# A change to a kernel

A Trainium2 kernel in Tile. Each change is traced through the code before it is run; then its result is given, and at the end why.

## The inputs

From the reference program:

~~~python
D_MODEL = 1024
BATCH = 1
SEQ = 1024
DEPTH = 1
NSA_HEADS = 8
NSA_KV_GROUPS = 2
NSA_HPG = NSA_HEADS // NSA_KV_GROUPS
NSA_HEAD_DIM = 64
NSA_WIDTH = NSA_HEADS * NSA_HEAD_DIM
KV_WIDTH = NSA_KV_GROUPS * NSA_HEAD_DIM
CMP_BLOCK = 32
CMP_STRIDE = 16
CMP_HIDDEN = 128
SEL_BLOCK = 64
SEL_TOPK = 16
WINDOW = 512
Q_BLOCK = 128
S5_GROUP = 16
S5_WIDTH = 512
S5_GROUPS = S5_WIDTH // S5_GROUP
S5_STATE = 64
DT_MIN = 1e-3
DT_MAX = 1e-1
D_FF = 2816
CONV_WIDTH = 3
COLS_Q = NSA_WIDTH
COLS_KV = 6 * KV_WIDTH
COLS_NSA_GATE = 3 * NSA_HEADS
COLS_S5 = S5_WIDTH
COLS_MERGE = 2 * D_MODEL
IN_COLS = COLS_Q + COLS_KV + COLS_NSA_GATE + COLS_S5 + COLS_MERGE
LN_EPS = 1e-5
NEG_INF = -1e30
SEL_FORCE = 1e9
kernel_name = 'hybrid_nsa_s5_convffn_deepnorm_adaln'
_first_inputs = setup_inputs
_narrow_inputs = setup_inputs
~~~

The reference program's inputs, by name, type and shape:

~~~text
x: float32 [1, 1024, 1024]
c: float32 [1, 1024]
w_ada: float32 [1, 1024, 6144]
b_ada: float32 [1, 6144]
w_in: float32 [1, 1024, 3864]
pe_ck: float32 [1, 32, 64]
w_ck1: float32 [1, 32, 64, 128]
w_ck2: float32 [1, 128, 64]
pe_cv: float32 [1, 32, 64]
w_cv1: float32 [1, 32, 64, 128]
w_cv2: float32 [1, 128, 64]
w_nsa_out: float32 [1, 512, 1024]
s5_a_re: float32 [1, 32, 64]
s5_a_im: float32 [1, 32, 64]
s5_b_re: float32 [1, 32, 64, 16]
s5_b_im: float32 [1, 32, 64, 16]
s5_c_re: float32 [1, 32, 16, 64]
s5_c_im: float32 [1, 32, 16, 64]
s5_d: float32 [1, 32, 16]
s5_log_dt: float32 [1, 32]
w_s5_glu: float32 [1, 512, 2048]
w_o: float32 [1, 1024, 1024]
ln1_g: float32 [1, 1024]
ln1_b: float32 [1, 1024]
w_up: float32 [1, 1024, 5632]
conv_w: float32 [1, 3, 5632]
conv_b: float32 [1, 5632]
w_down: float32 [1, 2816, 1024]
ln2_g: float32 [1, 1024]
ln2_b: float32 [1, 1024]
~~~

## The kernel

This version passes the check below. Parts that the changes do not touch are left out, as marked.

~~~python
import math
from contextlib import ExitStack
import concourse.bass as bass
import concourse.tile as tile
from concourse import mybir
from concourse._compat import with_exitstack
from concourse.masks import make_identity
F32 = mybir.dt.float32
F32R = mybir.dt.float32r
I32 = mybir.dt.int32
AF = mybir.ActivationFunctionType
OP = mybir.AluOpType
PSUM = bass.MemoryType.PSUM
P = 128
T = 1024
D = 1024
KD = D // P
NT = T // P
# ... lines 19 to 21 left out
DFF = 2816
NF = DFF // P
NEG = -1.0e30
EPS = 1.0e-5
ALPHA = 2.0 ** 0.25
# ... lines 27 to 33 left out
):
    nc = tc.nc
    V, A, G, TE, SP = nc.vector, nc.scalar, nc.gpsimd, nc.tensor, nc.sync
    cst = ctx.enter_context(tc.tile_pool(name="cst", bufs=1))
    sp = ctx.enter_context(tc.tile_pool(name="sp", bufs=1))
    pp = ctx.enter_context(tc.tile_pool(name="pp", bufs=1, space=PSUM))
    dp = ctx.enter_context(tc.tile_pool(name="dp", bufs=1, space=bass.MemoryType.DRAM))
    def ap(t, off, *dims):
        return bass.AP(tensor=t.tensor, offset=t.offset + off, ap=[list(d) for d in dims])
    def At(shape, dt=F32, name="a"):
        return sp.tile(shape, dt, name=name, tag="A", bufs=4)
    def Bt(shape, dt=F32, name="b"):
        return sp.tile(shape, dt, name=name, tag="B", bufs=20)
    def Ct(shape, dt=F32, name="c"):
        return sp.tile(shape, dt, name=name, tag="C", bufs=4)
    def mm(name="mm"):
        return pp.tile([P, 1024], F32, name=name, tag="mm", bufs=2)
    def ps(shape=(P, 512), name="ps"):
        return pp.tile(list(shape), F32, name=name, tag="ps", bufs=4)
    def st(shape, name, bufs=2, dt=F32):
        return sp.tile(shape, dt, name=name, tag=name, bufs=bufs)
    bc = lambda a, shape: a.to_broadcast(list(shape))
    class Stream:
# ... lines 57 to 59 left out
        def add(self, pieces, shape, eng=None, dest=None, raw_only=False, scale=None):
            self.specs.append((pieces, shape, eng, dest, raw_only, scale))
            return len(self.specs) - 1
        def load(self, upto):
            while self.nl < min(upto, len(self.specs)):
                pieces, shape, eng, dest, _, _ = self.specs[self.nl]
# ... lines 66 to 68 left out
                    r = sp.tile([P] + list(shape), F32, name="wr", tag="wr", bufs=3)
# ... lines 70 to 73 left out
        def split(self, upto):
            while self.ns < min(upto, len(self.specs)):
                i = self.ns
                _, shape, eng, dest, raw_only, scale = self.specs[i]
# ... lines 78 to 103 left out
    W = Stream()
    def colw(w, ncols, c0, n, k0=0, nk=8):
        return ap(w, k0 * P * ncols + c0, [ncols, P], [P * ncols, nk], [1, n])
    def mm3(po, wh, wl, rh, rl, start, stop, skip=False):
        TE.matmul(po, wh, rh, start=start, stop=False, skip_group_check=skip)
        TE.matmul(po, wh, rl, start=False, stop=False, skip_group_check=skip)
        TE.matmul(po, wl, rh, start=False, stop=stop, skip_group_check=skip)
    ident = cst.tile([P, P], F32, name="ident")
# ... lines 112 to 153 left out
        elif kind in "cC":
# ... lines 155 to 158 left out
        for _ in range(n_late(kind, n) if (kind, n) != ("n", 1) else 0):
# ... lines 160 to 198 left out
        V.tensor_scalar(v, var, EPS, None, op0=OP.add)
# ... lines 200 to 203 left out
        V.scalar_tensor_tensor(dst, t, 1.5, dst, op0=OP.add, op1=OP.mult)
# ... lines 205 to 215 left out
    mod = cst.tile([P, 4, 8], F32, name="mod")
# ... lines 217 to 237 left out
    for c0 in range(0, NT, 4):
# ... lines 239 to 314 left out
    bias_t = lambda: sp.tile([P, 2176], F32, name="bias", tag="bias", bufs=1)
# ... lines 316 to 330 left out
        for a, src in enumerate((s5_c_re, s5_c_im)):
# ... lines 332 to 376 left out
        V.tensor_scalar(nn, nn, MAGIC, None, op0=OP.subtract)
# ... lines 378 to 383 left out
        V.tensor_scalar(q, nn, 0.25, MAGIC, op0=OP.mult, op1=OP.add)
        V.tensor_scalar(q, q, MAGIC, None, op0=OP.subtract)
        V.scalar_tensor_tensor(q, q, -4.0, nn, op0=OP.mult, op1=OP.add)
        V.tensor_mul(z, q, q)
        V.tensor_scalar(nn, z, 2.5, None, op0=OP.is_gt)
        V.scalar_tensor_tensor(nn, z, 0.5, nn, op0=OP.is_lt, op1=OP.subtract)
        V.scalar_tensor_tensor(q, z, 1.0, q, op0=OP.is_equal, op1=OP.mult)
# ... lines 391 to 394 left out
        V.scalar_tensor_tensor(a1, a1, 1.0, ang, op0=OP.add, op1=OP.mult)
# ... lines 396 to 398 left out
        V.tensor_scalar(a2, a2, 1.0, None, op0=OP.add)
# ... lines 400 to 478 left out
    x1_d = dp.tile([T, D], F32, name="x1_d")
# ... lines 480 to 518 left out
    def s5_steps():
# ... lines 520 to 561 left out
        E = ret.pop()
        for q4 in range(4):
# ... lines 564 to 623 left out
            e0, e1 = E[:, 0], E[:, 1]
# ... lines 625 to 643 left out
            X = Bt([P, 2, 4, P], name="s5X")
# ... lines 645 to 652 left out
            for g2 in range(2):
                pr = slice(64 * g2, 64 * g2 + 64)
                V.tensor_sub(X[0:64, g2, :, N2], r0[pr, 0, :, N1], r0[pr, 1, :, N1])
                V.tensor_add(X[64:128, g2, :, N2], r1[pr, 0, :, N1], r1[pr, 1, :, N1])
                yield 2.3
            r0 = r1 = None
            if q4 < 3:
                yield from S["make_E"](q4 + 1, ret)
                E = ret.pop()
            else:
                yield None
            Y = Bt([P, 8, 2, 4, 16], name="s5Y")
            for sh in range(2):
                py = ps(name="s5py")
                for s2 in range(2):
                    s = 2 * sh + s2
                    o = 256 * s2
                    for g2 in range(2):
                        c0 = slice(o + P * g2, o + P * g2 + P)
                        TE.matmul(py[:, c0], U[:, g2, s], Tt[:, g2, s], start=(s2 == 0 and g2 == 0), stop=False,
                                  skip_group_check=True)
                        TE.matmul(py[:, c0], X[:, g2, s], S["VB"][:, g2, s], start=False, stop=True, skip_group_check=True)
                pyr = py.rearrange("p (s g j h) -> p s g j h", s=2, g=2, j=8)
                for g2 in range(2):
                    for s2 in range(2):
                        A.activation(Y[:, :, g2, 2 * sh + s2], pyr[:, s2, g2], AF.Gelu_apprx_tanh)
            A.dma_start(ap(ys_d, q4 * 1024, [4096, P], [1, 1024]), Y.rearrange("p j g s h -> p (j g s h)"))
            U = Tt = X = Y = py = pyr = None
    S5_US, N_HAND = 6.0, 18
    block, debt = [0], [0.0]
    def s5_block(budget):
        debt[0] = max(debt[0] - budget, -budget)
        while debt[0] < 0:
            t = next(s5, 0)
            if t == 0:
                break
            if t is None:
# ... lines 690 to 694 left out
    def gemmT(p, wh, wl, rh, rl, K):
        for h in range(2):
            if h:
                s5_block(S5_US)
            c0 = slice(512 * h, 512 * h + 512)
            for k in range(K):
                mm3(p[:, c0], wh[:, k], wl[:, k], rh(k)[:, c0], rl(k)[:, c0], k == 0, k == K - 1)
    def late(v, k, hold={}):
# ... lines 703 to 705 left out
        if k < KD - 1:
            return
        acc = hold.pop(v)
# ... lines 709 to 713 left out
        SP.dma_start(br, ap(b_ada, v * D, [0, 1], [1, D]))
        for h in range(2):
            p = ps(name="grow")
            TE.matmul(p[0:1], ones[:, 0:1], acc[:, 512 * h:512 * h + 512], start=True, stop=True)
            V.tensor_add(br[:, 512 * h:512 * h + 512], br[:, 512 * h:512 * h + 512], p[0:1])
        SP.dma_start(gr_d[gi:gi + 1], br)
    sgs = {}
    def z_gate(m):
        wh, wl = W.get(zm_i[m])
# ... lines 723 to 727 left out
        gemmT(sgs[m], wh, wl, hH, hL, KD)
    late_n = [0]
    def late_steps(kind, n):
        for _ in range(n_late(kind, n)):
            late(*lateada[late_n[0]])
            late_n[0] += 1
    def z_out(m):
        sg = Bt([P, 1024], name="sg")
        A.activation(sg, sgs.pop(m), AF.Tanh, scale=0.5)
# ... lines 737 to 740 left out
    def raw_kv(a):
        pe = pe_ck if a == 0 else pe_cv
        per = Bt([32, 2, 64], name="per")
        SP.dma_start(per, ap(pe, 0, [64, 32], [0, 2], [1, 64]))
        wh, wl = W.get(kc_i[a])
        p = mm("kc")
        gemmT(p, wh, wl, hH, hL, KD)
        pt = ps(name="pet")
        TE.transpose(pt[:, 0:32], per.rearrange("p a d -> p (a d)"), ident[0:32, 0:32])
        peT = Bt([P, 32], name="peT")
        V.tensor_copy(peT, pt[:, 0:32])
        R = [Bt([P, 8, 2, 64], name="cR") for _ in range(2)]
        for g in range(2):
            raw = p[64 * g:64 * g + 64].rearrange("p (m r) -> p r m", r=16)
            for par in range(2):
                o = slice(64 * par, 64 * par + 64)
# ... lines 757 to 762 left out
        for ab in range(2):
            for q in range(2):
                t = Bt([P, 4, 2, P], F32R, name="cRs")
                src = R[ab][:, 4 * q:4 * q + 4].rearrange("p r g m -> p r (g m)")
                A.activation(t[:, :, 0], src, AF.Copy)
                V.tensor_sub(t[:, :, 1], src, t[:, :, 0].bitcast(F32))
                Rs[a].append(t)
    ph_ = {}
    def compress_mm(a, ab):
        if ab == 0:
            ph_[a] = ps((P, 256), name="ph")
        w1h, w1l = W.get(ck1_i[a, ab])
# ... lines 775 to 779 left out
    def compress(a):
        compress_mm(a, 1)
        ph = ph_.pop(a)
        w2 = w_ck2 if a == 0 else w_cv2
        w2r = Bt([P, 64], name="w2r")
        SP.dma_start(w2r, ap(w2, 0, [64, P], [1, 64]))
        Rs[a] = None
        hx, hy = Bt([P, 2, P], name="chx"), Bt([P, P], name="chy")
        A.activation(hx[:, 0], ph[:, 128:256], AF.Copy)
        V.tensor_add(hx[:, 0], ph[:, 0:128], hx[:, 0])
        A.activation(hx[:, 1], hx[:, 0], AF.Tanh, scale=0.5)
        V.scalar_tensor_tensor(hy, hx[:, 1], 1.0, hx[:, 0], op0=OP.add, op1=OP.mult)
        V.tensor_scalar(hy, hy, 0.5, None, op0=OP.mult)
        hh, hl = Bt([P, P], F32R, name="chh"), Bt([P, P], F32R, name="chl")
        A.activation(hh, hy, AF.Copy)
        V.tensor_sub(hl, hy, hh.bitcast(F32))
        w2h, w2l = Bt([P, 2, 64], F32R, name="w2h"), Bt([P, 2, 64], F32R, name="w2l")
        for d in range(2):
            A.activation(w2h[:, d], w2r, AF.Copy)
            V.tensor_sub(w2l[:, d], w2r, w2h[:, d].bitcast(F32))
        if a == 0:
            pk = ps((P, P), name="pkc")
            mm3(pk, w2h.rearrange("p a d -> p (a d)"), w2l.rearrange("p a d -> p (a d)"), hh, hl, True, True)
            pk3 = pk.rearrange("p (g n) -> p g n", g=2)
            for g in range(2):
                A.activation(KH[0, g][:, 0:64], pk3[:, g], AF.Copy)
                V.tensor_sub(KL[0, g][:, 0:64], pk3[:, g], KH[0, g][:, 0:64].bitcast(F32))
        else:
            pv = ps((P, P), name="pvc")
            for g in range(2):
                s = slice(64 * g, 64 * g + 64)
                mm3(pv[0:64, s], hh[:, s], hl[:, s], w2h[:, 0], w2l[:, 0], True, True, skip=True)
            pv3 = pv[0:64].rearrange("p (g d) -> p g d", g=2)
            A.activation(vcs[0:64, :, 0:64], pv3, AF.Copy)
            V.tensor_sub(vcs[0:64, :, 64:128], pv3, vcs[0:64, :, 0:64].bitcast(F32))
    Vs = []
    gate = cst.tile([P, NT, 24], F32, name="gate")
    any_c = cst.tile([P, 1], F32, name="any_c")
    G.memset(any_c, 1.0)
    G.affine_select(any_c, any_c, pattern=[[0, 1]], compare_op=OP.is_ge, fill=0.0, base=-31, channel_multiplier=1)
    def values(th):
        Vs.extend(Bt([P, 2, 2, 2, P], F32R, name="Vs") for _ in range(2))
        pn = [ps((P, 280), name="pn") for _ in range(4)]
        for kk, (k0, nk) in enumerate(((0, 3), (3, 3), (6, 2))):
            wh, wl = W.get(nat_i[th, kk])
            for k2 in range(nk):
                k = k0 + k2
                for i4 in range(4):
                    c0 = slice(P * (4 * th + i4), P * (4 * th + i4) + P)
                    TE.matmul(pn[i4], hH(k)[:, c0], wh[:, k2], start=(k == 0), stop=False)
                    TE.matmul(pn[i4], hH(k)[:, c0], wl[:, k2], start=False, stop=False)
                    TE.matmul(pn[i4], hL(k)[:, c0], wh[:, k2], start=False, stop=(k == 7))
        for i4 in range(4):
            i = 4 * th + i4
            v = Vs[i // 2][:, i % 2]
            src = pn[i4][:, 0:256].rearrange("p (s g d) -> p s g d", s=2, g=2)
            A.activation(v[:, :, :, 0:64], src, AF.Copy)
            V.tensor_sub(v[:, :, :, 64:128], src, v[:, :, :, 0:64].bitcast(F32))
            A.activation(gate[:, i], pn[i4][:, 256:280], AF.Tanh, scale=0.5)
        gs = gate[:, 4 * th:4 * th + 4]
        V.tensor_scalar(gs, gs, 0.5, 0.5, op0=OP.mult, op1=OP.add)
        if th == 0:
            V.tensor_scalar(gate[:, 0, 0:24:3], gate[:, 0, 0:24:3], any_c, None, op0=OP.mult)
    KH, KL = {}, {}
    Q = {}
    def keys(b):
        wh, wl = W.get(kq_i["k", b])
        p = mm("kT")
        gemmT(p, wh, wl, hH, hL, KD)
        for g in range(2):
            if b == 0:
                KH[b, g], KL[b, g] = Ct([P, 1088], F32R, name="kh"), Ct([P, 1088], F32R, name="kl")
                kh, kl = KH[b, g][:, 64:], KL[b, g][:, 64:]
            else:
                kh, kl = KH[b, g], KL[b, g] = Bt([P, 1024], F32R, name="kh"), Bt([P, 1024], F32R, name="kl")
            src = p[64 * g:64 * g + 64]
            own, oth = slice(64 * g, 64 * g + 64), slice(64 - 64 * g, 128 - 64 * g)
            A.activation(kh[own], src, AF.Copy)
            A.activation(kh[oth], src, AF.Copy)
            V.tensor_sub(kl[own], src, kh[own].bitcast(F32))
            V.tensor_sub(kl[oth], src, kh[own].bitcast(F32))
    def queries(m):
        wh, wl = W.get(kq_i["q", m])
        p = mm("qT")
        gemmT(p, wh, wl, hH, hL, KD)
        for hh in range(2):
            q = Bt([P, 1024], F32R, name="q")
            own, oth = slice(64 * hh, 64 * hh + 64), slice(64 - 64 * hh, 128 - 64 * hh)
            sc = 0.125 * 2.0 ** (2 * m + hh)
            A.activation(q[own], p[own], AF.Copy, scale=sc)
# ... lines 870 to 872 left out
    with tc.manual_schedule(engines={V.engine, A.engine, G.engine, TE.engine}):
# ... lines 874 to 881 left out
    assert next(s5, 0) == 0
# ... lines 883 to 887 left out
    W.over_raw = False
# ... lines 889 to 894 left out
    G.tensor_scalar(bias0, bias0, 0.5, 1.0, op0=OP.mult, op1=OP.mult)
    sel_ = lambda a, pat, base, cm: G.affine_select(a, a, pattern=pat, compare_op=OP.is_ge, fill=NEG, base=base,
# ... lines 897 to 905 left out
    def stage1(hp, i, res):
# ... lines 907 to 912 left out
        joint = i < NT - 1
        if (hp, i) in EARLY:
            ts = [Bt([P, 1024], name="Pm") for _ in range(i + 1)]
# ... lines 916 to 921 left out
        ng = st([P, 2, 3], "ng", 3)
        dn = st([P, 2, 3], "dn", 3)
        fc = st([P, 2, 3], "fc", 3)
# ... lines 925 to 927 left out
        for ii in range(2):
# ... lines 929 to 931 left out
            def cmp_min(pc):
                V.tensor_tensor_reduce(Pm[ii][:, CC:CC + 64], pc, bt[:, BCM + 64 * i:BCM + 64 * i + 64], scale=sl,
                                       scalar=3.0e38, op0=OP.add, op1=OP.min, accum_out=ng[:, ii, 0:1])
            p = mm("Ss")
            b0, o = (0, 64) if joint else (64, 0)
            for c0 in range(0, ns + o, 512):
                c1 = min(ns + o, c0 + 512)
                TE.matmul(p[:, c0:c1], lq, KC0[:, b0 + c0:b0 + c1], start=True, stop=False)
                TE.matmul(p[:, c0:c1], lq, KC1[:, b0 + c0:b0 + c1], start=False, stop=True)
            V.tensor_tensor_reduce(Pm[ii][:, 0:ns], p[:, o:o + ns], bt[:, 1024 - ns:1024], scale=sl, scalar=3.0e38,
                                   op0=OP.add, op1=OP.min, accum_out=ng[:, ii, 1:2])
            if joint:
                cmp_min(p[:, 0:64])
            yield
            p = mm("Sw")
            for c0 in range(0, nw, 512):
                c1 = min(nw, c0 + 512)
                TE.matmul(p[:, c0:c1], lq, KH[1, g][:, k0 + c0:k0 + c1], start=True, stop=False, skip_group_check=True)
                TE.matmul(p[:, c0:c1], lq, KL[1, g][:, k0 + c0:k0 + c1], start=False, stop=True, skip_group_check=True)
# ... lines 951 to 953 left out
            V.tensor_tensor_reduce(Pm[ii][:, CW:CW + nw], p[:, 0:nw], bt[:, BW + 640 - nw:BW + 640], scale=sl,
                                   scalar=3.0e38, op0=OP.add, op1=OP.min, accum_out=ng[:, ii, 2:3])
# ... lines 956 to 958 left out
            for br, c0, n in rng:
                A.activation(Pm[ii][:, c0:c0 + n], Pm[ii][:, c0:c0 + n], AF.Exp, bias=ng[:, ii, br:br + 1], scale=-1.0,
                             accum_out=dn[:, ii, br:br + 1])
            V.reciprocal(fc[:, ii], dn[:, ii])
# ... lines 963 to 965 left out
            yield
# ... lines 967 to 969 left out
    def stage2(hp, i, res):
# ... lines 971 to 975 left out
        items.append((CC, vcs[:, g]))
        if i % 2 == 0:
            accs[hp] = ps(name="oacc")
        acc = accs[hp]
        a0 = 256 * (i % 2)
        def flush(gr, ptile, first, last):
            nmm = 2 * len(gr)
            n = 0
            for hl in range(2):
                for w, (_, vt) in enumerate(gr):
                    n += 1
                    TE.matmul(acc[:, a0:a0 + 256], vt, ptile[:, hl, 256 * w:256 * w + 256],
                              start=(first and n == 1), stop=(last and n == nmm), skip_group_check=True)
        pend = []
        for gi in range(0, len(items), 2):
            gr = items[gi:gi + 2]
            p = ps(name="pT")
            wt = 256 * len(gr)
            for w, (c0, _) in enumerate(gr):
                for e in range(2):
                    o = 256 * w + P * e
                    TE.transpose(p[:, o:o + P], Pm[e][:, c0:c0 + P], ident)
            pt = Ptr[:, pt_n[0] % 4]
            pt_n[0] += 1
            A.activation(pt[:, 0, 0:wt], p[:, 0:wt], AF.Copy)
            V.tensor_sub(pt[:, 1, 0:wt], p[:, 0:wt], pt[:, 0, 0:wt].bitcast(F32))
            if len(pend) == 2:
                flush(*pend.pop(0), False)
            pend.append((gr, pt, gi == 0))
            yield
        while pend:
            flush(*pend.pop(0), len(pend) == 0)
        if i % 2 == 1:
# ... lines 1009 to 1012 left out
            tmp = sp.tile([64, 512], F32, name="otmp", tag="misc", bufs=2)
            A.activation(tmp, acc[64:128], AF.Copy)
# ... lines 1015 to 1018 left out
        if i == IORD[hp][-1]:
# ... lines 1020 to 1023 left out
            oT.pop((hp, "y"))
            Q[2 * hp] = Q[2 * hp + 1] = None
    def merge(a, na, b, nb):
        da = db = 0
        while da < na or db < nb:
            if db >= nb or (da < na and da * nb <= db * na):
                next(a, None)
                da += 1
            else:
                next(b, None)
                db += 1
        for _ in a:
            pass
        for _ in b:
            pass
    yr, yT = {}, []
    def load_y(kt):
        yr[kt] = Bt([P, 8, P], name="yr")
        for b in range(2):
            SP.dma_start(yr[kt][:, :, 64 * b:64 * b + 64],
                         ap(ys_d, (2 * (kt % 2) + b) * 1024 + (kt // 2) * 64, [4096, P], [128, 8], [1, 64]))
    def make_yT(kt):
        yh, yl = (Ct if kt < 2 else Bt)([P, 1024], F32R, name="yh"), Bt([P, 1024], F32R, name="yl")
        for jh in range(2):
            p = ps(name="pyT")
            for j4 in range(4):
                j = 4 * jh + j4
                TE.transpose(p[:, P * j4:P * j4 + P], yr[kt][:, j], ident)
            src = p.rearrange("p (j c) -> p j c", j=4)
            dst = lambda t: t.rearrange("p (c j) -> p j c", j=8)[:, 4 * jh:4 * jh + 4]
            A.activation(dst(yh), src, AF.Copy)
            V.tensor_sub(dst(yl), src, dst(yh).bitcast(F32))
        yr.pop(kt)
        yT.append((yh, yl))
    units = [(hp, i) for hp in range(NH // 2) for i in IORD[hp]]
    res = [dict() for _ in units]
    for n in range(AHEAD):
        for _ in stage1(*units[n], res[n]):
# ... lines 1062 to 1066 left out
    for n, u in enumerate(units):
# ... lines 1068 to 1071 left out
        else:
            for _ in s2:
                pass
        res[n].clear()
# ... lines 1076 to 1080 left out
    KH = KL = Q = Vs = Ptr = None
    def brow(dst, src, off):
        SP.dma_start(dst, ap(src, off, [0, P], [1, D]))
    b1, g1b = bias_t(), Bt([P, 1024], name="g1b")
    l1g, l1b = b1[:, 0:1024], b1[:, 1024:2048]
    brow(g1b, gr_d, 0)
    V.tensor_scalar(g1b, g1b, 0.5, None, op0=OP.mult)
    brow(l1g, ln1_g, 0)
    brow(l1b, ln1_b, 0)
    W.scales[0] = g1b
    mixF = [At([P, 8, 512], name="mixF") for _ in range(2)]
    sgs = {}
    def load_sg(d):
        if d < KD:
            ga, gb = Bt([P, 1024], name="ga"), Bt([P, 1024], name="gb")
            SP.dma_start(ga, zm_d[d])
            SP.dma_start(gb, zm_d[8 + d])
            sgs[d] = (ga, gb)
    def split_mix(i, khs=(0, 1)):
        for kh in khs:
            ms = Bt([P, 2, 4, P], F32R, "ms")
            src = mixF[i // 4][:, 4 * kh:4 * kh + 4, P * (i % 4):P * (i % 4) + P]
            A.activation(ms[:, 0], src, AF.Copy)
            G.tensor_sub(ms[:, 1], src, ms[:, 0].bitcast(F32))
            mss.setdefault(i, []).append(ms)
    mss = {}
    load_sg(0)
    wo = []
    for d in range(KD):
        ga, gb = sgs.pop(d)
        wa = W.get(p3_i[d][0])
# ... lines 1112 to 1115 left out
        wb = W.get(p3_i[d][1])
        load_sg(d + 1)
        V.scalar_tensor_tensor(ga, ga, 1.0, pa, op0=OP.add, op1=OP.mult)
        s2 = Ct([P, 1024], name="s2")
        for h in range(2):
            c0 = slice(512 * h, 512 * h + 512)
            pg = ps(name="zg2")
            for k in range(4):
                mm3(pg, wb[0][:, k], wb[1][:, k], yT[k][0][:, c0], yT[k][1][:, c0], k == 0, k == 3)
            A.activation(s2[:, c0], pg, AF.Tanh, scale=0.5)
            V.scalar_tensor_tensor(s2[:, c0], s2[:, c0], 1.0, pz[:, c0], op0=OP.add, op1=OP.mult)
            V.scalar_tensor_tensor(s2[:, c0], gb[:, c0], 1.0, s2[:, c0], op0=OP.add, op1=OP.mult)
            V.scalar_tensor_tensor(mixF[h][:, d], s2[:, c0], 0.5, ga[:, c0], op0=OP.mult, op1=OP.add)
        if 2 <= d < 6:
            wo.append(W.get(wo_i[d - 2]))
        if d == 5:
            split_mix(0, (0,))
    oT = yT = None
    wo += [W.get(i) for i in wo_i[4:]]
    h2s, ops, y0 = {}, {}, []
    OPA = (3, 5, 6, 7)
    def operand(j):
        if j in OPA:
            t = At([P, 2, 4, 512], F32R, "h2a")
# ... lines 1140 to 1146 stand in the diff
            if t is not None:
                pass
# ... lines 1149 to 1196 stand in the diff
            set_operand(j, q, a, b, op, V, V, c0, c1, a if j != 2 else None)
    def ln_scale(src):
        m = st([P, 2], "lnm")
        rs = st([P, 1], "lnr")
        nm = st([P, 1], "lnn")
        stats(m, src)
        rsqrt(rs, m[:, 1:2], 1)
        V.scalar_tensor_tensor(nm, m[:, 0:1], -1.0, rs, op0=OP.mult, op1=OP.mult)
        return m, rs, nm
    def ln_affine(dst, src, gm, bt):
        mv_ = st([P, 2], "lnm")
        rs = st([P, 1], "lnr")
        stats(mv_, src)
        V.scalar_tensor_tensor(dst, src, mv_[:, 0:1], gm, op0=OP.subtract, op1=OP.mult)
        rsqrt(rs, mv_[:, 1:2], 1)
        V.scalar_tensor_tensor(dst, dst, rs, bt, op0=OP.mult, op1=OP.add)
    def normalize(dst, src, split=False):
        m, rs, nm = ln_scale(src)
        if split:
# ... lines 1216 to 1221 stand in the diff
        if tag == "B":
            return Bt([P, 2, 4, P], F32R, name=name)
        return sp.tile([P, 2, 4, P], F32R, name=name, tag=tag, bufs=2)
    lo, hi = slice(0, 512), slice(512, 1024)
    f32 = lambda t: t.bitcast(F32)
    class Pair:
        def __init__(self, f):
            self.f, self.w, self.bank, self.taken, self.t, self.cv = f, {}, {}, set(), None, {}
            self.e = V if f < 2 else G
            self.c1 = W.get(up_i[f][0], ahead=1 if f < 2 else 3, split=1)
        def low(self):
            self.c0 = W.get(up_i[self.f][1], ahead=1 if self.f < 1 else 3, split=1)
        def plain(self, es):
            w = self.w
            if 1 in es:
                self.t12 = wtile("wh", "uh"), wtile("wl", "ul")
            h, l = self.t12
            for e in es:
                src = self.c1[:, 4:8] if e else self.c0[:, 0:4]
                A.activation(h[:, e], src, AF.Copy)
# ... lines 1242 to 1263 stand in the diff
            self.less_hi(es)
            self.less_lo(es)
        def cross_add(self):
            self.us1 = sp.tile([P, 4, P], F32, name="us1", tag="misc", bufs=2)
            V.tensor_add(self.us1, self.c0[:, 0:4], self.c1[:, 4:8])
        def cross_hl(self):
            t, us1 = wtile("C", "u1"), self.us1
            A.activation(t[:, 0], us1, AF.Copy)
            self.e.tensor_sub(t[:, 1], us1, f32(t[:, 0]))
            self.w[1] = t[:, 0], t[:, 1]
            self.us1 = None
        def sums_add(self):
            self.us2 = Bt([P, 2, 4, P], name="us")
            V.tensor_add(self.us2.rearrange("p a k c -> p (a k) c"), self.c0, self.c1)
            self.c0 = self.c1 = None
        def sums_hl(self):
            h, l, t = wtile("wh", "uh"), wtile("wl", "ul"), self.us2
            A.activation(h, t, AF.Copy)
            self.e.tensor_sub(l, t, f32(h))
            self.w[6], self.w[7] = (h[:, 0], l[:, 0]), (h[:, 1], l[:, 1])
            self.us2 = None
# ... lines 1285 to 1293 stand in the diff
            if bk in "YZ" and "Y" not in self.bank:
                p = mm("up")
                self.bank["Y"], self.bank["Z"] = p[:, 0:512], p[:, 512:]
            elif bk not in self.bank:
                self.bank[bk] = ps(name="up" + bk)
            po = self.bank[bk][:, c]
            wh, wl = self.w[j] if part == 0 else self.w.pop(j)
            for q in range(4):
                h, l = (t[:, c] for t in ops[j][q])
                TE.matmul(po, wh[:, q], h, start=(q == 0 and j not in (3, 4, 7)), stop=False, skip_group_check=True)
                TE.matmul(po, wh[:, q], l, start=False, stop=False, skip_group_check=True)
                TE.matmul(po, wl[:, q], h, start=False, stop=(q == 3), skip_group_check=True)
            if take and self.f < 2 and j in (1, 2, 5):
                self.take(j, c)
        def take(self, j, c=slice(0, 512)):
            t, r = self.parts()
            po = self.bank["Z" if j == 2 else "Y" if j == 5 else "X"][:, c]
            if j == 1:
                V.tensor_sub(r, po, t)
            elif 7 - j in self.taken:
                V.tensor_add(t[:, c], po, t[:, c])
            else:
                A.activation(t[:, c], po, AF.Copy)
            self.taken.add(j)
        def tap0(self, e, half, src):
            if e not in self.cv:
                self.cv[e] = Bt([P, 1024], name="cv")
            m = self.f + NF * e
            A.activation(self.cv[e][:, half], src, AF.Identity, bias=cw[:, 3, m:m + 1], scale=cw[:, 2, m:m + 1])
        def taps(self, e, half, src):
            m, dst, c = self.f + NF * e, self.cv[e], half.start
            for d in (1, 2):
                V.scalar_tensor_tensor(dst[:, c + d:c + 512], src[:, 0:512 - d], cw[:, 2 - d, m:m + 1],
                                       dst[:, c + d:c + 512], op0=OP.mult, op1=OP.add)
        def seam(self, e, src):
            m, dst = self.f + NF * e, self.cv[e]
            for d in (1, 2):
                V.scalar_tensor_tensor(dst[:, 512:512 + d], src[:, 512 - d:512], cw[:, 2 - d, m:m + 1],
                                       dst[:, 512:512 + d], op0=OP.mult, op1=OP.add)
        def value_hi(self):
            t, _ = self.parts()
            Z = self.bank["Z"]
            self.tap0(0, hi, Z)
            V.tensor_sub(t, Z, t)
            self.taps(0, hi, Z)
        def value_lo(self):
            t, _ = self.parts()
            X = self.bank["X"]
            V.tensor_add(X, X, t)
            self.tap0(0, lo, X)
            self.taps(0, lo, X)
            self.seam(0, X)
        def gate_sum(self):
            _, r = self.parts()
            V.tensor_add(r, self.bank["V"], r)
        def gate(self):
            _, r = self.parts()
            Y, g = self.bank["Y"], self.bank["V"]
            V.tensor_add(g, Y, r)
            self.tap0(1, lo, Y)
            self.tap0(1, hi, g)
            self.taps(1, lo, Y)
            self.taps(1, hi, g)
            self.seam(1, Y)
        def out(self):
            cv = self.cv
            A.activation(cv[1], cv[1], AF.Silu)
            G.tensor_mul(cv[0], cv[0], cv[1])
            SP.dma_start(ff_d[self.f], cv[0])
    cw = cst.tile([P, 4, 2 * NF], F32, name="cw")
    for a in range(2):
        crow = sp.tile([88, P], F32, name="crow", tag="misc", bufs=2)
        if a == 0:
            SP.dma_start(crow, ap(conv_w, 0, [P, 88], [1, P]))
        else:
            SP.dma_start(crow[0:44], ap(conv_w, 4 * DFF, [P, 44], [1, P]))
            SP.dma_start(crow[44:88], ap(conv_b, 0, [P, 44], [1, P]))
        p = ps(name="cwp")
        TE.transpose(p[:, 0:88], crow, ident[0:88, 0:88])
# ... lines 1373 to 1415 stand in the diff
        while len(ff_l) < min(n, NF):
            t = Bt([P, 1024], F32R, name="fl")
            SP.dma_start(t.bitcast(F32), ff_d[len(ff_l)])
            ff_l.append(t)
    ff_l = []
    def prep_down(f):
        load_ff(f + 1)
        fh, fl = Bt([P, 1024], F32R, name="fh"), ff_l[f]
        ff_l[f] = None
        A.activation(fh, fl.bitcast(F32), AF.Copy)
        V.tensor_sub(fl, fl.bitcast(F32), fh.bitcast(F32))
        ffs[f] = (fh, fl), W.get(dn_i[f], ahead=2, split=1)
        load_ff(f + 1 + 0)
    def down(p, fs, i, n):
        s = slice(512 * n, 512 * n + 512)
        c0 = slice(P * i, P * i + P)
        for e, f in enumerate(fs):
# ... lines 1433 to 1436 left out
    def out_rows(i):
        f = facc[i]
        if i == NT - 1:
            mv_ = st([P, 2], "lnm")
            rs = st([P, 1], "lnr")
            stats(mv_, f)
            V.scalar_tensor_tensor(f, f, mv_[:, 0:1], l2g, op0=OP.subtract, op1=OP.mult)
            rsqrt(rs, mv_[:, 1:2], 1)
            CUT = (512,)
            for q, (a, b) in enumerate(zip((0,) + CUT, CUT + (1024,))):
                V.scalar_tensor_tensor(f[:, a:b], f[:, a:b], rs, l2b[:, a:b], op0=OP.mult, op1=OP.add)
                (A if q % 2 else SP).dma_start(ap(out, i * P * D + a, [D, P], [1, b - a]), f[:, a:b])
            return
        m, rs, nm = ln_scale(f)
        A.activation(f, f, AF.Identity, bias=nm, scale=rs)
        V.tensor_mul(f[:, 0:512], f[:, 0:512], l2g[:, 0:512])
# ... lines 1453 to 1485 stand in the diff
    pairs[1].sums_add()
    pairs[1].sums_hl()
    def step(f):
        pr, last = pairs[f], pairs.pop(f - 1)
        nx = None
        if f < NF - 1:
            nx = pairs[f + 1] = Pair(f + 1)
            nx.low()
        pr.product(2)
        last.gate()
        last.out()
        pr.product(5)
        pr.take(2)
        if nx:
            nx.cross_add()
            nx.less_sub((0, 1))
            nx.cross_hl()
            nx.less_hi((0, 1))
        pr.take(5)
        if nx:
            nx.plain((1, 0))
            nx.sums_add()
        pr.product(1)
        pr.take(1)
        if nx:
            nx.less_lo((0, 1))
        pr.product(4)
        pr.value_hi()
        pr.product(7)
        pr.value_lo()
        pr.product(6)
        pr.gate_sum()
        if nx:
            nx.sums_hl()
        pr.product(3)
    def step1():
        pr, last = pairs[1], pairs.pop(0)
        nx = pairs[2] = Pair(2)
        nx.low()
        pr.product(1, take=False)
        last.value_hi()
        last.value_lo()
        pr.take(1)
        nx.plain((0, 1))
        pr.product(6)
        last.gate_sum()
        last.gate()
        last.out()
        pr.product(7)
        nx.cross_add()
        nx.less_sub((0, 1))
        nx.cross_hl()
        nx.less_hi((0, 1))
        pr.value_hi()
        nx.sums_add()
        nx.less_lo((0, 1))
# ... lines 1542 to 1551 stand in the diff
    brow(g2b, gr_d, D)
    W.scales[1] = g2b
    load_ff(len(DG[0]))
    for f_ in DG[0]:
        prep_down(f_)
    facc = [Ct([P, 1024], name="facc") if i % 4 < 2 else
            sp.tile([P, 1024], F32, name="facc", tag=("wh", "wl")[i % 2], bufs=2) for i in range(NT)]
    for i in range(NT):
        SP.dma_start(facc[i], ap(x1_d, i * P * D, [D, P], [1, D]))
    pr.gate()
    pr.out()
    snaps = None
    b1 = bias_t()
    l2g, l2b = b1[:, 0:1024], b1[:, 1024:2048]
    brow(l2g, ln2_g, 0)
    brow(l2b, ln2_b, 0)
    for g, fs in enumerate(DG):
        nxt = list(DG[g + 1]) if g + 1 < len(DG) else []
        for i in range(NT):
            if nxt:
                prep_down(nxt.pop(0))
            for n in range(2):
                p = ps(name="dn")
                down(p, fs, i, n)
                s = slice(512 * n, 512 * n + 512)
                V.scalar_tensor_tensor(facc[i][:, s], facc[i][:, s], ALPHA if g == 0 else 1.0, p, op0=OP.mult, op1=OP.add)
            if g == len(DG) - 1:
                out_rows(i)
        for f in fs:
            ffs.pop(f)
# ... lines 1582 to 1585 left out
def kernel(**inputs):
# ... lines 1587 to 1593 left out
    for name in _INS:
        a = _np.ascontiguousarray(inputs[name])
        arrays[f"in_{name}_dram"] = a
        args.append(nc.dram_tensor(f"in_{name}_dram", a.shape, _mybir.dt.from_np(a.dtype), kind="ExternalInput").ap())
    for i, (shape, dtype) in enumerate(_OUTS):
        dt = _mybir.dt.from_np(_np.dtype(dtype))
        args.append(nc.dram_tensor(f"out_{i}_dram", shape, dt, kind="ExternalOutput").ap())
# ... lines 1601 to 1605 left out
~~~

## The check

Each version is built for the chip and then run in the instruction-level simulator with its race detector on. The run must end, and the outputs must be finite and agree with the reference within bounds. A version can fail by a data race, a semaphore race, a deadlock, NaN or inf, wrong values, a read of memory that it has not written, or a refusal by the build. The simulator fills memory that was never written with NaN and refuses most reads of bytes that still belong to an earlier tile. Tile gives a tile its slot at its first write; tiles of one tag take their slots in the order in which the code first writes them, while other ready work may be reordered; a deadlock over slots is found when the kernel is built. The race detector takes semaphore waits and drains, with what follows from them, as order. Queue order serves between TensorE's matmuls and transposes, except in the row-tile case below; on another engine it does not order a compute instruction's write after an earlier compute instruction's read, whatever the distance. It also counts as data races, when nothing orders them, two engines on one PSUM bank and 32-partition quadrant, reads included; two matmuls from different row tiles of one tiling mode into one bank and quadrant; and two Pool instructions in which different Q7 cores both read or both write the same 16 partitions, the cores being counted from each operand's start partition. A wait on an engine's compute instruction covers its earlier compute instructions. Most reads of SBUF or PSUM bytes last written under another tensor's name are refused, padding included.

## Change 1, to the kernel above

~~~diff
--- before.py
+++ after.py
@@ -1140,7 +1140,6 @@
             ops[j] = [(t[:, 0, q], t[:, 1, q]) for q in range(4)]
         else:
             ops[j] = [(t[:, 0], t[:, 1]) for t in [Bt([P, 2, 512], F32R, "h2b") for _ in range(4)]]
-    sum_n = [0]
     def set_operand(j, q, a, b=None, op=None, e0=None, e1=None, c0=0, c1=512, t=None):
         hi, lo = (t[:, c0:c1] for t in ops[j][q])
         if b is not None:
@@ -1149,48 +1148,43 @@
             elif c1 - c0 == 512:
                 t = sp.tile([P, 512], F32, name="h2s", tag="misc", bufs=2)
             else:
-                sum_n[0] += 1
-                o = 1024 + 256 * (sum_n[0] % 4)
-                t = snaps[:, o:o + 256]
+                t = sp.tile([P, 256], F32, name="h2s", tag="misc", bufs=2)
             e0.tensor_tensor(t, a, b, op=op)
             a = t
         A.activation(hi, a, AF.Copy)
         e1.tensor_sub(lo, a, hi.bitcast(F32))
-    def h2_rows(i0, ni, ys):
+    def h2_rows(i0, ni, ys, q):
         n = P * ni
-        for q in range(4):
-            p = ps(name="h2p")
-            if ni == 4:
-                p1 = ps(name="h2p")
-            for e in range(2):
-                k = q + 4 * e
-                pe = (p, p1)[e] if ni == 4 else p[:, n * e:n * e + n]
-                for i4 in range(ni):
-                    TE.transpose(pe[:, P * i4:P * i4 + P], h2s[i0 + i4][:, P * k:P * k + P], ident)
-                A.activation(ys[q][e], pe, AF.Identity, bias=mod[:, 3, k:k + 1], scale=mod[:, 2, k:k + 1])
-        for i4 in range(ni):
-            h2s.pop(i0 + i4)
-    def h2_first():
-        y0.extend((t[:, 0], t[:, 1]) for t in [Bt([P, 2, 512], name="h2y") for _ in range(4)])
-        h2_rows(0, 4, y0)
-        operand(5)
-        for q in range(4):
-            e0, e1 = (G, G)
-            set_operand(5, q, y0[q][0], y0[q][1], OP.add, e0, e1)
-    def h2_second():
-        operand(3)
-        for q in range(4):
-            set_operand(3, q, y0[q][0], e1=G)
-    y1 = []
-    def h2_next(part):
-        if part == 0:
+        p = ps(name="h2p")
+        if ni == 4:
+            p1 = ps(name="h2p")
+        for e in range(2):
+            k = q + 4 * e
+            pe = (p, p1)[e] if ni == 4 else p[:, n * e:n * e + n]
+            for i4 in range(ni):
+                TE.transpose(pe[:, P * i4:P * i4 + P], h2s[i0 + i4][:, P * k:P * k + P], ident)
+            A.activation(ys[q][e], pe, AF.Identity, bias=mod[:, 3, k:k + 1], scale=mod[:, 2, k:k + 1])
+    y1, part0 = [], []
+    def h2_first(q):
+        if q == 0:
+            y0.extend((t[:, 0], t[:, 1]) for t in [Bt([P, 2, 512], name="h2y") for _ in range(4)])
+        h2_rows(0, 4, y0, q)
+    def h2_next(part, q):
+        if part == 0 and q == 0:
             y1.extend((t[:, 0], t[:, 1]) for t in [Bt([P, 2, 512], name="h2y") for _ in range(4)])
         c = slice(256 * part, 256 * part + 256)
-        h2_rows(4 + 2 * part, 2, [(a[:, c], b[:, c]) for a, b in y1])
-    def h2_sums(j, c0=0, c1=512):
+        h2_rows(4 + 2 * part, 2, [(a[:, c], b[:, c]) for a, b in y1], q)
+    def h2_op(j, q):
         if j not in ops:
             operand(j)
-        for q in range(4):
+        if j == 5:
+            set_operand(5, q, y0[q][0], y0[q][1], OP.add, V, V)
+        else:
+            set_operand(3, q, y0[q][0], e1=V)
+    def h2_sums(j, c0=0, c1=512, qs=range(4)):
+        if j not in ops:
+            operand(j)
+        for q in qs:
             (a11, a12), (a21, a22) = (t[:, c0:c1] for t in y0[q]), (t[:, c0:c1] for t in y1[q])
             a, b, op = {2: (a21, a22, OP.add), 1: (a11, a22, OP.add), 4: (a22, None, None),
                         6: (a21, a11, OP.subtract), 7: (a12, a22, OP.subtract)}[j]
@@ -1216,6 +1210,34 @@
             V.tensor_scalar(dst[:, 0:512], src[:, 0:512], rs, nm, op0=OP.mult, op1=OP.add)
         c0 = 512 if split else 0
         A.activation(dst[:, c0:], src[:, c0:], AF.Identity, bias=nm, scale=rs)
+    def row_norms(hr, xi, p, i, split):
+        s, m = st([P, 4], "lns"), st([P, 4], "lnm4")
+        v, t, rs = st([P, 2], "lnv"), st([P, 2], "lnt"), st([P, 2], "lnr2")
+        def inv_std(k):
+            c = slice(k, k + 1)
+            V.tensor_scalar(v[:, c], s[:, 2 * k + 1:2 * k + 2], 1.0 / D, EPS, op0=OP.mult, op1=OP.add)
+            A.activation(t[:, c], v[:, c], AF.Sqrt)
+            V.reciprocal(rs[:, c], t[:, c])
+            V.tensor_mul(t[:, c], rs[:, c], rs[:, c])
+            V.scalar_tensor_tensor(t[:, c], t[:, c], -0.5, v[:, c], op0=OP.mult, op1=OP.mult)
+            V.scalar_tensor_tensor(rs[:, c], t[:, c], 1.5, rs[:, c], op0=OP.add, op1=OP.mult)
+        V.scalar_tensor_tensor(hr, xi, ALPHA, p, op0=OP.mult, op1=OP.add, accum_out=s[:, 0:1])
+        V.tensor_scalar(m[:, 0:1], s[:, 0:1], -1.0 / D, None, op0=OP.mult)
+        A.activation(p, hr, AF.Square, bias=m[:, 0:1], accum_out=s[:, 1:2])
+        V.scalar_tensor_tensor(xi, hr, m[:, 0:1], l1g, op0=OP.add, op1=OP.mult)
+        yield
+        inv_std(0)
+        V.scalar_tensor_tensor(xi, xi, rs[:, 0:1], l1b, op0=OP.mult, op1=OP.add, accum_out=s[:, 2:3])
+        V.tensor_scalar(m[:, 1:2], s[:, 2:3], -1.0 / D, None, op0=OP.mult)
+        SP.dma_start(ap(x1_d, i * P * D, [D, P], [1, D]), xi)
+        A.activation(hr, xi, AF.Square, bias=m[:, 1:2], accum_out=s[:, 3:4])
+        yield
+        inv_std(1)
+        V.tensor_mul(m[:, 2:3], m[:, 1:2], rs[:, 1:2])
+        if split:
+            V.tensor_scalar(hr[:, 0:512], xi[:, 0:512], rs[:, 1:2], m[:, 2:3], op0=OP.mult, op1=OP.add)
+        c0 = 512 if split else 0
+        A.activation(hr[:, c0:], xi[:, c0:], AF.Identity, bias=m[:, 2:3], scale=rs[:, 1:2])
     def wtile(tag, name):
         if tag == "C":
             return Ct([P, 2, 4, P], F32R, name=name)
@@ -1242,22 +1264,26 @@
                 self.e.tensor_sub(l[:, e], src, f32(h[:, e]))
                 w[5 if e else 2] = h[:, e], l[:, e]
         def less_sub(self, es):
+            if self.f < 2:
+                t = sp.tile([P, 4, P], F32, name="ush", tag="misc", bufs=2)
+                self.us = {e: t for e in es}
+            elif 0 in es:
+                self.us = Bt([P, 2, 4, P], name="us")
             if 0 in es:
-                self.us = Bt([P, 2, 4, P], name="us")
                 self.t34 = wtile("C", "uh"), wtile("B", "ul")
             for e in es:
                 src = self.c0 if e else self.c1
-                V.tensor_sub(self.us[:, e], src[:, 4 * e:4 * e + 4], src[:, 4 - 4 * e:8 - 4 * e])
+                V.tensor_sub(self.us[e] if self.f < 2 else self.us[:, e], src[:, 4 * e:4 * e + 4], src[:, 4 - 4 * e:8 - 4 * e])
         def less_hi(self, es):
             v = slice(None) if len(es) == 2 else es[0]
-            A.activation(self.t34[0][:, v], self.us[:, v], AF.Copy)
+            A.activation(self.t34[0][:, v], self.us[v] if self.f < 2 else self.us[:, v], AF.Copy)
         def less_lo(self, es):
             h, l = self.t34
             v = slice(None) if len(es) == 2 else es[0]
-            V.tensor_sub(l[:, v], self.us[:, v], f32(h[:, v]))
+            V.tensor_sub(l[:, v], self.us[v] if self.f < 2 else self.us[:, v], f32(h[:, v]))
             for e in es:
                 self.w[3 + e] = h[:, e], l[:, e]
-            if 1 in es:
+            if self.f < 2 or 1 in es:
                 self.us = None
         def less(self, es):
             self.less_sub(es)
@@ -1285,9 +1311,8 @@
         def parts(self):
             o = 1024 * (self.f % 2)
             if self.t is None:
-                self.t = (sp.tile([P, 512], F32, name="upt", tag="misc", bufs=2) if self.f == 1 else
-                          snaps[:, o:o + 512])
-            return self.t, snaps[:, o + 512:o + 1024]
+                self.t = part0[0][:, o // 2:o // 2 + 512] if self.f < 2 else snaps[:, o:o + 512]
+            return self.t, None if snaps is None else snaps[:, o + 512:o + 1024]
         def product(self, j, part=None, take=True):
             c = slice(0, 512) if part is None else slice(256 * part, 256 * part + 256)
             bk = "Z" if j in (2, 4) else "Y" if j in (3, 5) else "X" if j in (1, 7) else "V"
@@ -1373,43 +1398,78 @@
         V.tensor_copy(cw[:, 2 * a:2 * a + 2], p[:, 0:88].rearrange("p (a b) -> p a b", a=2))
     split_mix(0, (1,))
     pairs = {}
-    for i in range(NT):
-        half, i4 = i // 4, i % 4
+    def row(i, fill, late):
         xi = Bt([P, 1024], name="xi")
         SP.dma_start(xi, ap(x, i * P * D, [D, P], [1, D]))
         p = mm("wo")
-        c0 = slice(P * i4, P * i4 + P)
-        for kh, ms in enumerate(mss.pop(i)):
-            for k4 in range(4):
-                k = 4 * kh + k4
-                for n in range(2):
-                    s = slice(512 * n, 512 * n + 512)
-                    TE.matmul(p[:, s], ms[:, 0, k4], wo[k][0][:, s], start=(k == 0), stop=False)
-                    TE.matmul(p[:, s], ms[:, 0, k4], wo[k][1][:, s], start=False, stop=False)
-                    TE.matmul(p[:, s], ms[:, 1, k4], wo[k][0][:, s], start=False, stop=(k == KD - 1))
-        if i + 1 < NT:
-            split_mix(i + 1)
-        hr = (Ct if i < 6 else Bt)([P, 1024], name="hr")
-        V.scalar_tensor_tensor(hr, xi, ALPHA, p, op0=OP.mult, op1=OP.add)
-        ln_affine(xi, hr, l1g, l1b)
-        SP.dma_start(ap(x1_d, i * P * D, [D, P], [1, D]), xi)
-        normalize(hr, xi, i == NT - 1)
+        msl = mss.pop(i)
+        for k in range(KD):
+            ms, k4 = msl[k // 4], k % 4
+            for n in range(2):
+                s = slice(512 * n, 512 * n + 512)
+                TE.matmul(p[:, s], ms[:, 0, k4], wo[k][0][:, s], start=(k == 0), stop=False)
+                TE.matmul(p[:, s], ms[:, 0, k4], wo[k][1][:, s], start=False, stop=False)
+                TE.matmul(p[:, s], ms[:, 1, k4], wo[k][0][:, s], start=False, stop=(k == KD - 1))
+            if k % 2:
+                for g in fill[k // 2]:
+                    g()
+        ms = None
+        msl.clear()
+        if i == NT - 1:
+            wo.clear()
+        hr = (Ct if i < 4 or i in (5, 6) else Bt)([P, 1024], name="hr")
         h2s[i] = hr
-        if i == 4:
-            h2_first()
-        if i == 6:
-            h2_second()
-            h2_next(0)
-            for f in range(2):
-                pairs[f] = Pair(f)
-                pairs[f].plain((1,))
-                pairs[f].less((0,))
-                if f == 0:
-                    pairs[f].low()
-                    pairs[f].plain((0,))
-                    pairs[f].less((1,))
+        steps = row_norms(hr, xi, p, i, i == NT - 1)
+        for l in late:
+            next(steps, None)
+            for g in l:
+                g()
+    g1b = W.scales[0] = snaps = None
+    none = [[]] * 4
+    for i in range(4):
+        row(i, none, [[lambda: split_mix(i + 1)], [], []])
+    hand = tc.manual_schedule(engines={V.engine, A.engine, G.engine, TE.engine})
+    hand.__enter__()
+    mixs = lambda i: [[lambda: split_mix(i + 1, (0,))], [lambda: split_mix(i + 1, (1,))]] if i + 1 < NT else [[], []]
+    do = lambda f, *a: lambda: f(*a)
+    def drop(i0, i1):
+        for i in range(i0, i1):
+            h2s.pop(i)
+    def first_weights(f, step):
+        if step == 0:
+            pairs[f] = Pair(f)
+        elif step == 1:
+            pairs[f].plain((1,))
+        elif step == 2:
+            pairs[f].low()
+            pairs[f].plain((0,))
+        elif step == 3:
+            pairs[f].less((1,))
+        elif step == 5:
+            pairs[f].product(5, take=False)
+        elif step == 6:
+            pairs[f].take(5)
+        elif step == 7:
+            pairs[f].less((0,))
+        elif step == 4:
+            pairs[f].cross_add()
+            pairs[f].cross_hl()
+            pairs[f].sums_add()
+    row(4, mixs(4) + [[], []], [[], [], []])
+    m_ = mixs(5)
+    row(5, [m_[0] + [do(h2_first, 0)], m_[1] + [do(h2_first, 1)], [do(h2_first, 2)], [do(h2_first, 3), do(drop, 0, 4)]],
+        [[do(h2_op, 5, 0), do(h2_op, 5, 1)], [do(h2_op, 5, 2)], [do(h2_op, 5, 3)]])
+    row(6, mixs(6) + [[], []],
+        [[do(h2_op, 3, 0), do(h2_op, 3, 1)], [do(h2_op, 3, 2)], [do(h2_op, 3, 3), do(first_weights, 0, 0),
+                                                          do(first_weights, 0, 1)]])
+    part0.append(Bt([P, 1024], name="upt0"))
+    row(7, [[do(first_weights, 0, 7)], [do(first_weights, 0, 2), do(first_weights, 1, 0)],
+            [do(h2_next, 0, 0), do(h2_next, 0, 1), do(first_weights, 0, 3)],
+            [do(h2_next, 0, 2), do(h2_next, 0, 3), do(drop, 4, 6), do(first_weights, 0, 4),
+             do(first_weights, 1, 1)]],
+        [[do(first_weights, 0, 5), do(first_weights, 1, 5), do(first_weights, 1, 7)],
+         [do(first_weights, 0, 6), do(first_weights, 1, 6), do(h2_sums, 2, 0, 256, (0, 1))], [do(h2_sums, 2, 0, 256, (2, 3))]])
     mixF = wo = None
-    g1b = W.scales[0] = None
     snaps = bias_t()
     ffs = {}
     def load_ff(n):
@@ -1453,33 +1513,32 @@
         G.tensor_mul(f[:, 512:], f[:, 512:], l2g[:, 512:])
         G.tensor_add(f, f, l2b)
         SP.dma_start(ap(out, i * P * D, [D, P], [1, D]), f)
+    h2_sums(4, 0, 256)
     for f in range(2):
-        for j in (5, 3):
-            pairs[f].product(j)
-    for j in (2, 4):
-        h2_sums(j, 0, 256)
+        pairs[f].product(3)
     for j in (2, 4):
         pairs[0].product(j, 0)
-    h2_next(1)
-    for j in (2, 4):
-        h2_sums(j, 256, 512)
+    for q in range(4):
+        h2_next(1, q)
+    drop(6, 8)
+    for q in range(4):
+        h2_sums(2, 256, 512, (q,))
+        h2_sums(4, 256, 512, (q,))
     for j in (2, 4):
         pairs[0].product(j, 1)
-    pairs[0].cross_add()
-    pairs[0].cross_hl()
-    pairs[0].sums_add()
+    pairs[1].low()
+    pairs[1].plain((0,))
+    pairs[1].product(2)
     pairs[0].sums_hl()
     h2_sums(6)
-    pairs[1].low()
-    pairs[1].plain((0,))
+    pairs[0].product(6)
     pairs[1].less((1,))
-    pairs[1].product(2)
-    pairs[0].product(6)
+    pairs[1].product(4)
     h2_sums(1)
-    pairs[1].product(4)
     pairs[0].product(1)
     h2_sums(7)
     pairs[0].product(7)
+    part0.clear()
     y0 = y1 = None
     pairs[1].cross_add()
     pairs[1].cross_hl()
@@ -1542,10 +1601,10 @@
         pr.value_lo()
         pr.gate_sum()
         nx.sums_hl()
-    with tc.manual_schedule(engines={V.engine, A.engine, G.engine, TE.engine}):
-        step1()
-        for f in range(2, NF):
-            step(f)
+    step1()
+    for f in range(2, NF):
+        step(f)
+    hand.__exit__(None, None, None)
     pr = pairs.pop(NF - 1)
     ops.clear()
     g2b = Bt([P, 1024], name="g2b")
~~~

### Trace

1. Hunks, in order.
- `sum_n` goes. The 256-wide sum scratch moves from `snaps` to tag "misc" (2 bufs).
- `h2_rows`, `h2_first`, `h2_next`, `h2_op` and `h2_sums` now work per q. They use "ps" banks, the `y0`/`y1` tiles (tag B, 4 each), and ops 5 and 3 (tag A).
- `row_norms` is new. It uses small tags lns, lnm4, lnv, lnt and lnr2, accumulator outputs, and `p` in PSUM as scratch.
- `less_*`: for f < 2 the difference sits in "misc" instead of tag B.
- `parts`: for f < 2, `t` is half of `part0[0]`, a new tag B tile "upt0". `r` is None while `snaps` is None.
- The row loop becomes `row(i, fill, late)`. Rows 4 to 7 run inside `tc.manual_schedule` for V, A, G and TE, entered by hand. `hr` takes tag C for rows 0-3, 5 and 6, and tag B for rows 4 and 7.
- Pair work moves into rows 6 and 7, and the tail order changes. `hand.__exit__` now comes after the last `step`.

2. `row_norms` arithmetic. `m[:, 0:1]` is -mean, and the Square with bias -mean accumulates D·var. `inv_std` forms var + EPS, then square root, reciprocal and one Newton step. `xi` becomes (hr - mean)·l1g, then ·rs + l1b. The second norm uses m2 = -mean·rs. The values agree with what `ln_affine` and `normalize` computed. `A.activation(p, hr, AF.Square, ...)` writes fp32 to PSUM, which the Trainium skill's PSUM page allows for ScalarE. The V instruction reading `p` has only that one PSUM tensor input. The generator has two yields and `late` has three entries, so it always runs to its end.

3. Is `i` captured wrongly in `[[lambda: split_mix(i + 1)], [], []]`? The lambda is called inside that same `row(i, ...)`, so it sees the current i. `mss[4]` exists after row 3, and `mixs(4..6)` build 5 to 7 in the order kh 0, then kh 1. Closed.

4. Are pair weights ready before use? Pair 0: `plain((1,))` in row 6 gives w[5]. In row 7, step 7 gives w[3] and `t34`, step 2 gives `c0` and w[2], step 3 gives w[4], and step 4 gives `u1` and `us2` and clears c0 and c1. `product(5)` follows in late[0]. Pair 1: step 0 and step 1 in fills, then steps 5, 7 and 6. The order is sound. `take(5)` does not touch `r`, so `snaps` being None does no harm. `product(1)` of pair 0, which needs `r`, comes after `snaps = bias_t()`.

5. Tag "mm" has 2 slots: row 7's `p`, and the pair tiles. Pair 0's "up" takes the slot of row 6. Pair 1's "up" waits for row 7's last access to `p`, the Square, which is issued before late[0]. No cycle arises.

6. Tag C has 4 slots. `drop(0, 4)` runs in row 5's fill[3], before hr5 is written. Then come hr5, hr6, pair 0's `uh` and pair 0's `u1`, and pair 1's `uh` takes hr5's slot after `drop(4, 6)`. Four suffice here.

7. In-place sums: `a if j != 2 else None` overwrites a21 at j = 6, a11 at j = 1 and a12 at j = 7. The new order 2, 4, 6, 1, 7 uses each before it is overwritten. Ops 5 and 3 read `y0` earlier still. Values hold.

8. Tag B, `bufs=20`. Do the tiles fit in program order once row 7 is through? Where `wo` lives is in lines left out, but `wo.clear()` and the last matmul of row 7 are behind by then, so it is counted as 0. Held when `h2_sums(4, 0, 256)` starts:
- `y0`: 4 tiles "h2y", read until `h2_sums(7)`.
- `y1`: 4 tiles "h2y", written from row 7's fill[2].
- op 2: 4 tiles "h2b" (2 is not in `OPA = (3, 5, 6, 7)`), all four first written by the two `h2_sums(2, 0, 256, ...)` in row 7's late lists.
- pair 0's `wtile("B", "ul")`: 1, serving w[3] and w[4].
- pair 1's `wtile("B", "ul")`: 1, from step 7 in late[0].
- pair 0's `us2 = Bt(...)`: 1, written in fill[3] by `sums_add`, read by `sums_hl`.
- hr7: 1, since 7 is neither below 4 nor in (5, 6).
- "upt0": 1, written by `take(5)`.
That is 12 + 5 = 17. xi7 and row 7's `ms` tiles are finished.

9. `h2_sums(4, 0, 256)` calls `operand(4)`. 4 is not in OPA either, so four more "h2b" tiles are first written there, by `A.activation(hi, a, AF.Copy)` for q = 0..3. The total is 21 against 20. The write for q = 3 must wait for a release.

10. Which of the 17 can be released without that write?
- pair 0's `ul`: its last readers are `pairs[0].product(4, 0)` and `(4, 1)`, which read op 4 and come later.
- pair 1's `ul`: `pairs[1].product(4)`, later still.
- `us2`: `pairs[0].sums_hl()` is an A and V access after op 4 in A's order.
- hr7: its last readers are the transposes of `h2_next(1, q)`. On TE they come after `pairs[0].product(4, 0)`, which needs op 4 for q = 3.
- "upt0": read until `step1`.
- op 2: `product(2, 1)` and `pairs[1].product(2)`, later.
- `y0`, `y1`: `h2_sums(6)`, `(1)` and `(7)`, later on A and V.
None is free beforehand. A waits for a slot, and TE waits in `product(4, 0)` for A.

11. Could reordering break the cycle, by moving the hr7 transposes ahead? In the old code that stretch lay outside `manual_schedule`, whose later region began only at `step1()`. A similar count there (hr6 and hr7 in B, pair 1's `us` in B) also reached 21, and the scheduler could run `h2_next(1)` early to free the hr tiles. Now `hand.__enter__()` stands before row 4 and `hand.__exit__` after the last step, with TE, A and V all listed, so the written order holds on them. The inner workings of `manual_schedule` are not printed; its name and engine list are taken as fixing program order. Under that reading the freeing transposes cannot pass `product(4, 0)`.

12. Remaining places. "misc" with 2 slots: `ush`, `us1` and `h2s` are each consumed by the next few instructions, with no long hold. `part0.clear()` leaves `self.t` views in place. New small tags add little space.

13. Weighing. Arithmetic, ordering of weights, PSUM and tags C and mm all close. Tag B needs 21 slots at op 4 with q = 3. Every release stands behind that write in the engines' fixed order, so the builder should report a slot deadlock before anything runs. The only doubt is how strictly the manual schedule holds, or an early release not visible here. The forecast is a deadlock at build.

Verdict before the run: it deadlocks (chance of passing: 23 in 100).

### Result

The version deadlocked.

~~~text
DeadlockException: Deadlock detected!
Tile wr_8881 (needed by I-8882, InstDMACopy from kernel.py::71) is waiting for a slot of tag 'wr' (without tag= or offset=, a tile's tag is its name) of pool 'sp' (bufs=3); all of that tag's slots are held by wr_8582, wr_8877, wr_8879.
Tile h2b_8742 (needed by I-8749, InstActivation from kernel.py::1154) is waiting for a slot of tag 'B' of pool 'sp' (bufs=20); all of that tag's slots are held by h2b_8709, h2b_8710, h2b_8711, h2b_8712, h2b_8739, h2b_8740, h2b_8741, h2y_8312, h2y_8313, h2y_8314, h2y_8315, h2y_8596, h2y_8597, h2y_8598, h2y_8599, hr_8655, ul_8564, ul_8693, upt0_8546, us_8649.
If the tiles on a line above must be live at the same time, raise bufs= for their tag or give some of them another tag.
  line 1660, in kernel: with _tile.TileContext(nc, schedule_with_timeline_sim=True) as tc:
~~~

## Trying a fix

Steps 8 to 10 found this: `h2b_8742`, op 4's last tile, is the 21st of tag B. `upt0_8546` is the avoidable holder, and would overfill `h2_sums(1)` too. The repair places those halves in `snaps`, whose "bias" slot frees before `take(5)`.

~~~diff
--- before.py
+++ after.py
@@ -1165,5 +1165,5 @@
                 TE.transpose(pe[:, P * i4:P * i4 + P], h2s[i0 + i4][:, P * k:P * k + P], ident)
             A.activation(ys[q][e], pe, AF.Identity, bias=mod[:, 3, k:k + 1], scale=mod[:, 2, k:k + 1])
-    y1, part0 = [], []
+    y1 = []
     def h2_first(q):
         if q == 0:
@@ -1312,6 +1312,6 @@
             o = 1024 * (self.f % 2)
             if self.t is None:
-                self.t = part0[0][:, o // 2:o // 2 + 512] if self.f < 2 else snaps[:, o:o + 512]
-            return self.t, None if snaps is None else snaps[:, o + 512:o + 1024]
+                self.t = snaps[:, o:o + 512]
+            return self.t, snaps[:, o + 512:o + 1024]
         def product(self, j, part=None, take=True):
             c = slice(0, 512) if part is None else slice(256 * part, 256 * part + 256)
@@ -1463,5 +1463,5 @@
         [[do(h2_op, 3, 0), do(h2_op, 3, 1)], [do(h2_op, 3, 2)], [do(h2_op, 3, 3), do(first_weights, 0, 0),
                                                           do(first_weights, 0, 1)]])
-    part0.append(Bt([P, 1024], name="upt0"))
+    snaps = bias_t()
     row(7, [[do(first_weights, 0, 7)], [do(first_weights, 0, 2), do(first_weights, 1, 0)],
             [do(h2_next, 0, 0), do(h2_next, 0, 1), do(first_weights, 0, 3)],
@@ -1471,5 +1471,4 @@
          [do(first_weights, 0, 6), do(first_weights, 1, 6), do(h2_sums, 2, 0, 256, (0, 1))], [do(h2_sums, 2, 0, 256, (2, 3))]])
     mixF = wo = None
-    snaps = bias_t()
     ffs = {}
     def load_ff(n):
@@ -1539,5 +1538,4 @@
     h2_sums(7)
     pairs[0].product(7)
-    part0.clear()
     y0 = y1 = None
     pairs[1].cross_add()
~~~

Tag B falls to exactly 20 at op 4, and to 20 at op 1, where `y0`, `y1` and three operands remain. The first write of `snaps` follows row 7's last read of `l1b` in code order, so "bias" gives no cycle. The risk is zero slack in B, a left-out user of B or "bias", or a later fault in the newly manual stretch. Passing is more likely than not. Chance of passing: 77 in 100.

The patched version passed the check.

The run confirms that tag `B` now fits its 20 slots; the patched version was not run on a chip. The patch cures the fault: `upt0` is gone. It gives up the separate scratch tile, so `take(5)` must now wait for row 7's last read of `l1b`. Moving `h2_next(1, q)` earlier would also free `hr7`, but would leave 21 at op 1. No run tested that second count alone.

## Why change 1 failed

The rule comes from the check's statement on slots and from the message: a tile takes its slot at its first write. When all slots are held, some holder's last access must be able to run without that write: it may not stand behind it in the same engine's fixed order, nor wait for it through another engine.

Before the change, the later `tc.manual_schedule` region began only at `step1()`. The same point could also need 21 slots, but the transposes that free `hr` tiles could run ahead, and pair 0's `sums_add` came after `h2_sums(4, ...)`.

On a chip. The build stops while the instructions are being ordered, so no program exists and nothing reaches a chip.

The trace in hindsight. The forecast was right. Steps 8 to 10 decided it and hold.

Step 11 rested on a reading of `manual_schedule` as keeping written order; the deadlock bears it out. Its count of 21 for the old code recounts: 8 `h2y`, 8 `h2b`, 2 `ul`, 1 `us`, 2 `hr`. Step 8 counted `wo` as 0 with its lines left out; no `wo` tile is among the holders.

The count stopped at op 4. By the printed lines, op 1 would have needed 21 as well with "upt0" in tag `B`. The arithmetic closed in steps 2 and 7 never ran in the failing version; the patched version ran it and agreed with the reference. The `wr` wait was not foreseen.

To carry over. When instructions move inside a fixed engine order, list every live tile of the shared tag at each new first write, and, where the live tiles outnumber the slots, check that some holder's last access can run without that write. An access written later on another engine also serves if nothing makes it wait for that write. A count that reordering once rescued may no longer fit.
